# A change to a kernel

A Trainium2 kernel in raw Bass. Each change is traced through the code before it is run; then its result is given, and at the end why.

## The inputs

From the reference program:

~~~python
D_MODEL = 1024
BATCH = 1
SEQ = 256
DEPTH = 2
CTX_LEN = 256
GRID_W = 64
Q_BLOCK = 128
ROPE_THETA = 10000.0
EPS = 1e-6
MLA_HEADS = 6
MLA_Q_RANK = 256
MLA_KV_RANK = 128
MLA_NOPE = 64
MLA_ROPE = 32
MLA_V = 64
MLA_WIDTH = MLA_HEADS * MLA_V
GQA_HEADS = 6
GQA_KV_HEADS = 2
GQA_HEAD_DIM = 64
GQA_WIDTH = GQA_HEADS * GQA_HEAD_DIM
CONV_CH = 256
CONV_K = 31
MIX_WIDTH = MLA_WIDTH + GQA_WIDTH + CONV_CH
L_MLA_KV = 0
L_MLA_KR = L_MLA_KV + MLA_KV_RANK
L_GQA_K = L_MLA_KR + MLA_ROPE
L_GQA_V = L_GQA_K + GQA_KV_HEADS * GQA_HEAD_DIM
KV_COLS = L_GQA_V + GQA_KV_HEADS * GQA_HEAD_DIM
OFF_MLA_Q = 0
OFF_KV = OFF_MLA_Q + MLA_Q_RANK
OFF_GQA_Q = OFF_KV + KV_COLS
OFF_CONV = OFF_GQA_Q + GQA_WIDTH
OFF_GATE = OFF_CONV + 2 * CONV_CH
IN_COLS = OFF_GATE + MIX_WIDTH
N_MIXERS = 3
DA_HEADS = 8
DA_HEAD_DIM = 64
DA_V_DIM = 2 * DA_HEAD_DIM
ROPE_F = DA_HEAD_DIM // 4
FN_GROUPS = 8
FN_GROUP_DIM = D_MODEL // FN_GROUPS
HY_ORDER = 2
HY_EMB = 33
HY_BANDS = (HY_EMB - 1) // 2
def setup_inputs(seed=0):
    out = dict(first_inputs(seed))
    for name, value in second_inputs(seed + 1).items():
        if name != "x":
            out[name + "_2"] = value
    return out
def setup_inputs(seed=0):
    import zlib
    import numpy as np
    out = dict(_drawn_inputs(seed))
    spreads = {}
    factors = {'ctx': 3.001,
     'norm_w': 5.288,
     'b_mod': 4.539,
     'mla_q_norm': 7.526,
     'mla_kv_norm': 8.0,
     'gqa_q_norm': 8.0,
     'gqa_k_norm': 8.0,
     'conv_dw_b': 8.0,
     'conv_ln_w': 8.0,
     'conv_ln_b': 8.0,
     'conv_pw_b': 8.0,
     'norm1_g_2': 8.0,
     'norm2_g_2': 3.69,
     'attn_lq1_2': 5.543,
     'attn_lk1_2': 8.0,
     'attn_subln_g_2': 8.0,
     'fnet_b_o_2': 7.095,
     'final_g_2': 2.839}
    for name, (base, spread) in spreads.items():
        noise = np.random.default_rng([zlib.crc32(name.encode()), seed]).standard_normal(out[name].shape)
        drawn = base * np.exp(spread * noise) if base else spread * noise
        out[name] = __import__('jax').numpy.asarray(drawn.astype(out[name].dtype))
    for name, factor in factors.items():
        out[name] = (out[name] * factor).astype(out[name].dtype)
    return out
~~~

## The kernel

This version passes the check below. Parts that the changes do not touch are left out, as marked.

~~~python
from contextlib import ExitStack
import math
import numpy as np
import concourse.bass as bass
from concourse import mybir
F32 = mybir.dt.float32
F32R = mybir.dt.float32r
I32 = mybir.dt.int32
U32 = mybir.dt.uint32
ALU = mybir.AluOpType
ACT = mybir.ActivationFunctionType
AX_X = mybir.AxisListType.X
P = 128
D = 1024
KT = D // P
LAT = 256
TOK = 512
EPS = 1e-6
# ... lines 19 to 25 left out
ROW = LAT + 2 * PAD
# ... lines 27 to 30 left out
FF_TILES = D_FF // P
EXPERTS = 8
SLOTS = 128
OVER = 3
FAR = 4096.0
LAM_INIT = 0.8 - 0.6 * math.exp(0.0)
SLOT = 4096
RING = 4
FRONT_RING = 3
MOE_RING = 7
HALF = SLOT // 2
HI_RING = 3
FF_CHUNKS = D_FF // 512
R_NORM, R_N1, R_N2, R_FB, R_FINAL, R_FINAL2, R_C, R_BMOD, R_ADA, R_ALL = 0, 2, 4, 6, 7, 8, 9, 13, 19, 31
S_MQ, S_MKV, S_GQ, S_GK, S_DWB, S_LNW, S_LNB, S_PWB, S_SUB, S_ALL = 0, 4, 6, 8, 10, 14, 18, 22, 26, 27
T_ID, T_SEL, T_PART, T_RED, T_EPS, T_ROW, T_FRONT = 0, 128, 136, 137, 142, 143, 160
T_ONES, T_ROT, T_ROT32 = 160, 288, 416
T_COS, T_SIN, T_COS32, T_SIN32 = 448, 704, 960, 1216
T_DFT, T_DFTC, T_DFTS, T_IOTA, T_UPPER, T_ALL = 1472, 1728, 2240, 2752, 3008, 3136
# ... lines 50 to 99 left out
    def next(self):
        b, n = self.g % 8, self.g // 8
        self.g += 1
        return b, n
    def skip(self, n):
        self.g += n
# ... lines 106 to 135 left out
def build(nc, a, table, out, dumps=None):
    chunks = weight_chunks(a)
    index = {}
    for i, (name, _) in enumerate(chunks):
# ... lines 140 to 144 left out
    landed_at, earlier, total, loads = [], [], [0] * RING, [0] * RING
    for i, (_, parts) in enumerate(chunks):
# ... lines 147 to 151 left out
    with ExitStack() as ctx:
        def sb(name, shape, dt=F32):
            return ctx.enter_context(nc.sbuf_tensor(name, shape, dt))
        def sem(name):
            return ctx.enter_context(nc.semaphore(name))
        S_SCRATCH = 21400
        with ExitStack() as under:
            ring, H, modrow, scratch = [under.enter_context(nc.sbuf_tensor(name, shape, F32)) for name, shape in (
                ("ring", [P, RING * SLOT]), ("H", [P, KT, TOK]), ("modrow", [P, 2, 512]), ("scratch", [P, S_SCRATCH]))]
            X = under.enter_context(nc.sbuf_tensor("X", [P, KT, TOK], F32))
        ring_r, H_r, modrow_r, scratch_r = [sb(name, shape, F32R) for name, shape in (
            ("ring_r", [P, RING * SLOT]), ("H_r", [P, KT * TOK]), ("modrow_r", [P, KT, P]), ("scratch_r", [P, S_SCRATCH]))]
        X_r = sb("X_r", [P, KT, TOK], F32R)
        tab = sb("tab", [P, T_ALL])
        vec = sb("vec", [P, KT, 32])
        svec = sb("svec", [P, 32])
        taps = sb("taps", [P, 2, 2 * CONV_K])
        mod = [sb(f"mod{m}", [P, (24, 24, 48, 48)[m], 2]) for m in range(4)]
        cond = sb("cond", [P, 2, KT, 34])
        root = sb("root", [P, 4, 48])
# ... lines 172 to 179 left out
        nmax = sb("nmax", [P, 2, 2])
        rsum = sb("rsum", [P, 2, 2])
        rinv = sb("rinv", [P, 4, 2])
        def view(off, *shape, memory=scratch):
            n = int(np.prod(shape))
            assert off + n <= S_SCRATCH, (off, shape)
            v = memory[:, off:off + n]
            if len(shape) == 2:
                return v.rearrange("p (a b) -> p a b", a=shape[0])
            if len(shape) == 3:
                return v.rearrange("p (a b c) -> p a b c", a=shape[0], b=shape[1])
            return v
# ... lines 192 to 207 left out
        UP_FLAT = view(14848, 4 * ROW)
# ... lines 209 to 239 left out
        M0 = (MOE_RING - RING) * SLOT
        H2T = view(M0, 2, D)
# ... lines 242 to 257 stand in the diff
        MX = view(R0 + 16, 2, 8)
        IXF = view(R0 + 48, 2, 8)
        OH1 = view(R0 + 64, 2, 8)
        OH2 = view(R0 + 80, 2, 8)
        MASK = view(R0 + 96, 2, 8)
        GW = view(R0 + 112, 2, 8)
        DIF = view(R0 + 128, 2)
        EXD = view(R0 + 130, 2)
        G1 = view(R0 + 132, 2)
        G2 = view(R0 + 134, 2)
        POSM = view(R0 + 136, 2, 8)
        NMSK = view(R0 + 152, 2, 8)
        OVR = view(R0 + 168, 1)
# ... lines 271 to 276 stand in the diff
        ident = tab[:, T_ID:T_ID + P]
        ones = tab[:, T_ONES:T_ONES + P]
        rot = tab[:, T_ROT:T_ROT + P]
        rot32 = tab[64:96, T_ROT32:T_ROT32 + 32]
        cos, sin = tab[:, T_COS:T_COS + LAT], tab[:, T_SIN:T_SIN + LAT]
        cos32, sin32 = tab[64:96, T_COS32:T_COS32 + LAT], tab[64:96, T_SIN32:T_SIN32 + LAT]
        bank_ready = [sem(f"bank_ready{b}") for b in range(8)]
        bank_taken = [sem(f"bank_taken{b}") for b in range(8)]
        pass_ready = [sem(f"pass_ready{b}") for b in range(8)]
        pass_taken = [sem(f"pass_taken{b}") for b in range(8)]
# ... lines 287 to 300 left out
        squares_ready = sem("squares_ready")
        sums_ready = sem("sums_ready")
        seed_ready = sem("seed_ready")
# ... lines 304 to 326 left out
        list_ready = sem("list_ready")
        pick_ready = sem("pick_ready")
# ... lines 329 to 335 stand in the diff
        tokens_landed = sem("tokens_landed")
        slot_rows_ready = sem("slot_rows_ready")
        row_turn = sem("row_turn")
# ... lines 339 to 346 stand in the diff
            return TOK if l == 0 else LAT
        def streams(n):
# ... lines 349 to 372 left out
        def unit1(l, u):
            per = 4 if l == 0 else 2
# ... lines 375 to 380 left out
        def squares(i):
            if i == 5:
                return H[:, :, LAT:TOK]
            return view(6144 if i in (1, 2) else 10752 if i < 5 else 12288 if i < 7 else 2048, KT, TOK)
# ... lines 385 to 439 left out
        def raw1(n, memory):
            name, l, c0, c1 = HALVES1[n]
            s0, width = slots[index[name][l]] * SLOT, WIDTH1.get(name, 512)
            w = memory[:, s0:s0 + KT * width].rearrange("p (k n) -> p k n", k=KT)
            return w[:, 4 * c1:4 * c1 + 4, :] if c0 is None else w[:, :, c0:c1]
        def high1(n):
            name, l, c0, c1 = HALVES1[n]
            rows, width = (4, 512) if c0 is None else (KT, c1 - c0)
            o = FRONT_RING * SLOT + n % 2 * HALF
# ... lines 449 to 455 stand in the diff
            s, off = moe_slots[h // 2 % MOE_RING], h % 2 * HALF
            memory, s = (in_ring, s) if s < RING else (in_scratch, s - RING)
            return memory[:, s * SLOT + off:s * SLOT + off + HALF]
# ... lines 459 to 485 left out
        OUT = view(0, 2, D)
# ... lines 487 to 511 left out
        def _(sp):
            sp.dma_start(xin[:, 0:2, :], a["x"][0].rearrange("(t p) d -> p t d", p=P)).then_inc(x_landed, 16)
            sp.dma_start(xin[:, 2:4, :], a["ctx"][0].rearrange("(t p) d -> p t d", p=P)).then_inc(x_landed, 16)
            for i, (_, parts) in enumerate(chunks):
# ... lines 516 to 520 left out
                if i == len(FIRST) * 2 + 1:
                    sp.dma_start(tab[:, T_FRONT:T_ALL], table[:, T_FRONT:T_ALL]).then_inc(table_rest_landed, 16)
# ... lines 523 to 548 left out
        def _(pool):
            for dst, src in small_loads[1::2]:
                pool.dma_start(dst, src).then_inc(vectors2_landed, 16)
# ... lines 552 to 558 stand in the diff
                pool.dma_start(token_rows[1 + P * tt:1 + P * tt + P, :], H2T[:, tt, :]).then_inc(rows_stored, 16)
            pool.wait_ge(rows_stored, 32)
            pool.wait_ge(list_ready, 1)
            passes = pool.value_load(LIST[0:1, 12:13], min_val=EXPERTS, max_val=EXPERTS + OVER)
            with pool.Fori(0, passes) as j:
                pool.wait_ge(slot_rows_ready, j + 1)
                pool.sem_inc(row_turn, 1)
# ... lines 566 to 571 stand in the diff
            taken_chunks = [0]
            release = []
            counts = {"h": 0, "h hi": 0, "sums": 0, "roots": 0, "mixed": 0, "half": 0}
            def product(out_, w, x_, first, last):
                m = nc.tensor.matmul(out_, w, x_, start=first, stop=last)
                if release and not last:
                    m.then_inc(release.pop(0), 1)
                return m
# ... lines 580 to 582 left out
            def start():
                b, n = t.next()
                if n:
                    pe.wait_ge(bank_taken[b], n)
                return b, n
            def group(parts, out_of, paced=None):
# ... lines 589 to 593 left out
                m.then_inc(bank_ready[b], 1)
# ... lines 595 to 601 left out
            def transposes(parts):
                b, _ = start()
                for dst, src, n in parts(bank[b]):
                    m = nc.tensor.transpose(dst, src, ident[0:n, 0:n])
                m.then_inc(bank_ready[b], 1)
            row_turn = {}
# ... lines 608 to 987 left out
            for n, (name, half) in enumerate(FF_HALVES):
                pe.wait_ge(lo_ready, SPLIT1 + n + 1)
                hi, lo = ff_high(n), ff_half(n, ring_r)
                if name.startswith("w2"):
# ... lines 992 to 995 left out
                    for k in range(FF_TILES // 2):
                        kk = FF_TILES // 2 * half + k
# ... lines 998 to 1017 left out
            for g in range(KT):
# ... lines 1019 to 1024 left out
                last.then_inc(bank_ready[b], 1)
# ... lines 1026 to 1041 left out
            for k in range(KT):
# ... lines 1043 to 1045 left out
                if k == KT - 1:
                    last.then_inc(bank_ready[rb], 1)
            pe.wait_ge(bank_taken[rb], rn + 1)
            for tt in range(2):
                group([(HIDDEN[:, P * tt:P * tt + P], tab[:, T_SEL:T_SEL + EXPERTS])], lambda bk: bk[:, 0:EXPERTS])
            for i in range(4):
# ... lines 1052 to 1057 stand in the diff
            group([(ones, MASK[:, 0, :]), (upper, MASK[:, 1, :])], lambda bk: bk[:, 0:EXPERTS])
            group([(MASK[:, tt, :], tab[:, T_ONES:T_ONES + 1]) for tt in range(2)], lambda bk: bk[0:EXPERTS, 0:1])
            counted = t.g - 1
            def gather_half(half):
# ... lines 1062 to 1066 left out
                last.then_inc(pass_ready[5 + half], 1)
# ... lines 1068 to 1071 left out
            for b in (5, 6):
                pe.sem_inc(pass_taken[b], 1)
            for _ in range(HI_RING):
                pe.sem_inc(hi_used, 1)
            pe.wait_ge(pick_ready, 1)
            gather_half(0)
            for _ in range(RANK_SKIP):
                b, _ = start()
                pe.sem_inc(bank_ready[b], 1)
                pe.sem_inc(bank_taken[b], 1)
# ... lines 1082 to 1087 left out
            nc.tensor.matmul(bank[b][0:1, 0:OVER], tab[0:EXPERTS, T_PART:T_PART + 1], SELR[0:EXPERTS, :],
                             start=True, stop=True)
            nc.tensor.matmul(bank[b][0:1, 3:4], tab[0:EXPERTS, T_ONES:T_ONES + 1], OVR[0:EXPERTS, :],
# ... lines 1091 to 1097 stand in the diff
            def turn_gathered(j):
                pe.wait_ge(tokens_landed, j * 16 + 16)
                for half in range(2):
                    pe.wait_ge(pass_taken[5 + half], j + 2)
                    for k in range(4):
# ... lines 1103 to 1108 stand in the diff
                    h, _, kind, i, _ = next(halves)
                    assert (kind, i) == (kind_, i_)
# ... lines 1111 to 1113 left out
                    for bank_ in ((3, 4) if by_bank else (None,)):
# ... lines 1115 to 1119 left out
                        for n_, (b, x_, (row, c0), _) in enumerate(these):
                            ends = last and b not in [q[0] for q in these[n_ + 1:]]
                            m = product(bank[b][:, :], x_[0], lo[:, row, c0:c0 + 512], False, ends)
                            if ends:
                                m.then_inc(pass_ready[b], 1)
                    if kind == "w2" and not last:
                        m.then_inc(hi_used, 1)
                    else:
                        release.append(hi_used)
                def up(b, kind, i):
                    for half in range(2):
                        ks = range(4 * half, 4 * half + 4)
                        half_products(kind, i, [(b, (HE[:, kk, :], HE_LO[:, kk, :]), (kk % 4, 0), kk == 0)
# ... lines 1133 to 1151 stand in the diff
                    if i < FF_CHUNKS:
                        pe.wait_ge(pass_taken[0], j * 7 + (i + 1))
                        up(0, "w1", i)
# ... lines 1155 to 1161 stand in the diff
                        pe.wait_ge(pass_taken[7], j + 2)
                        for tt in range(2):
                            last = nc.tensor.matmul(bank[7][:, 0:1], PICK[:, 0, tt, :], tab[:, T_ROW + tt:T_ROW + tt + 1],
# ... lines 1165 to 1174 stand in the diff
                                turn_gathered(j)
                            half_products("w2", i - 1, [
                                (3 + half, [x_[:, (i - 1) % 2, 2 * wh + q, :] for x_ in (HT, HT_LO)],
                                 (q, 512 * half), i == 1 and wh == 0 and q == 0)
# ... lines 1179 to 1208 stand in the diff
            t = Turns()
            chained = [0]
            counts = {"scaled": 0}
            def link(ins):
                chained[0] += 1
                ins.then_inc(act_chain, 1)
                act.wait_ge(act_chain, chained[0])
            act.dma_start(tab[:, 0:T_FRONT], table[:, 0:T_FRONT]).then_inc(table_landed, 16)
            for dst, src in small_loads[::2]:
                act.dma_start(dst, src).then_inc(vectors_landed, 16)
            def take(func, dst, src, b, n, **kw):
                act.wait_ge(bank_ready[b], n + 1)
                nc.scalar.activation(dst, src, func, **kw).then_inc(bank_taken[b], 1)
            def mix_high(k, t0, t1, b, n):
                act.wait_ge(bank_taken[b], n + 1)
                nc.scalar.activation(H_HI[:, k, t0:t1], GATE[:, k, t0:t1], ACT.Copy).then_inc(mix_hi, 1)
            def copy_and_square(dst, dsq, src, b, n):
                act.wait_ge(bank_ready[b], n + 1)
                nc.scalar.activation(dst, src, ACT.Copy)
                nc.scalar.activation(dsq, src, ACT.Square).then_inc(bank_taken[b], 1)
# ... lines 1229 to 1232 left out
            def seed(columns):
                b, n = t.next()
                act.wait_ge(bank_ready[b], n + 1)
                nc.scalar.activation(root[:, 1, 0:columns], bank[b][:, 0:columns], ACT.Abs_reciprocal_sqrt,
                                     bias=tab[:, T_EPS:T_EPS + 1]).then_inc(seed_ready, 1)
            def square(i, k, written):
                n_tok = norm_params(i)[0]
                if written:
                    act.wait_ge(bank_taken[written[k][0]], written[k][1] + 1)
                nc.scalar.activation(squares(i)[:, k, 0:n_tok], X[:, k, 0:n_tok], ACT.Square).then_inc(squares_ready, 1)
# ... lines 1243 to 1247 left out
            def norm(i, written, ahead=lambda k: None, after_seed=lambda: None, between=lambda: None):
# ... lines 1249 to 1260 left out
                if i in (1, 3):
                    for s, t0, t1 in streams(n_tok):
                        for k in range(KT):
# ... lines 1264 to 1268 left out
                            nc.scalar.activation((HHI if i == 1 else HHI2)[:, k, t0:t1], H[:, k, t0:t1], ACT.Identity,
                                                 bias=mod[m][:, shift * KT + k, s:s + 1]).then_inc(h_hi_ready, 1)
# ... lines 1271 to 1339 left out
                def gates(half):
                    for j in (2 * half, 2 * half + 1):
                        b, n = t.next()
                        take(ACT.Silu, GATE[:, j, 0:nq], bank[b][:, 0:nq], b, n)
# ... lines 1344 to 1462 left out
            for what, u in attention_steps(2 * DA_HEADS, FILL[2]):
# ... lines 1464 to 1467 left out
                elif what == "exps":
                    for i, (b, n) in enumerate(score_turns[u]):
                        act.wait_ge(max_ready, 72 + 2 * u + i + 1)
                        nc.scalar.activation(PR2[:, u % 2, i, :], bank[b][:, :], ACT.Exp,
                                             bias=nmax[:, u % 2, i:i + 1], accum_out=rsum[:, u % 2, i:i + 1])\
# ... lines 1473 to 1476 left out
                elif what == "values":
# ... lines 1478 to 1483 left out
                    if u in (HEADS_AHEAD, 2 * DA_HEADS - 1):
                        act.wait_ge(bank_taken[b], n + 1)
                        units = slice(0, HEADS_AHEAD) if u == HEADS_AHEAD else slice(HEADS_AHEAD, 2 * DA_HEADS)
                        nc.scalar.activation(ssq[:, 1, units], ssq[:, 0, units], ACT.Abs_reciprocal_sqrt, scale=1.0 / P,
                                             bias=tab[:, T_EPS:T_EPS + 1]).then_inc(heads_seed, 1)
            for g in range(4):
                b, n = t.next()
                take(ACT.Identity, H[:, 2 * g:2 * g + 2, 0:LAT], bank[b][:, :].rearrange("p (h q) -> p h q", h=2), b, n,
                     scale=subg[:, 0:1])
# ... lines 1493 to 1497 left out
            for n, (name, half) in enumerate(FF_HALVES):
# ... lines 1499 to 1511 left out
                elif name.startswith("w3"):
                    used = [t.next(), t.next()]
                    for j, (b, bn) in enumerate(used):
                        act.wait_ge(bank_ready[b], bn + 1)
                        nc.scalar.activation(HID[:, n - 1 + j, :], bank[b][:, 0:LAT], ACT.Copy).then_inc(part_ready, 1)
# ... lines 1517 to 1530 left out
            for g in range(KT):
                b, n = t.next()
                if g % 2 == 0:
                    take(ACT.Copy, H[:, g, 0:LAT], bank[b][:, 0:LAT], b, n)
            norm(6, x_tiles())
            b, n = t.next()
            take(ACT.Copy, HIDDEN[:, 0:LAT], bank[b][:, 0:LAT], b, n)
            t.skip(2)
# ... lines 1539 to 1544 stand in the diff
            def split_high(j, i):
                if i % 2 == 0:
# ... lines 1547 to 1549 left out
                nc.scalar.activation(HI_PARTS[i % HI_RING], raw_half(i), ACT.Copy).then_inc(hi_ready, 1)
            split_high(0, 0)
            def tokens_high(turn):
                for half in range(2):
                    act.wait_ge(pass_ready[5 + half], turn)
                    nc.scalar.activation(HE[:, 4 * half:4 * half + 4, :],
# ... lines 1556 to 1561 stand in the diff
                for what, i in moe_events():
                    if what == "split":
                        split_high(j, i)
                    elif what == "tokens":
# ... lines 1566 to 1600 stand in the diff
            t = Turns()
            v = nc.vector
            chained = [0]
            counts = {"roots": 0, "rope": 0, "h hi": 0, "mixed": 0}
            mod_last = {}
            def link(ins):
                chained[0] += 1
                ins.then_inc(dve_chain, 1)
                dve.wait_ge(dve_chain, chained[0])
            def ready():
                b, n = t.next()
                dve.wait_ge(bank_ready[b], n + 1)
                return b, n
            def written(b, n):
                dve.wait_ge(bank_taken[b], n + 1)
# ... lines 1616 to 1623 left out
            def mod_add(m, part, turn):
                b, n = turn
                dve.wait_ge(bank_ready[b], n + 1)
# ... lines 1627 to 1633 left out
            def roots(columns):
                y, p_, r = (root[:, i, 0:columns] for i in range(1, 4))
# ... lines 1636 to 1642 left out
            def add_squares(i, k):
# ... lines 1644 to 1647 left out
                total = v.tensor_tensor(squares(i)[:, k, 0:n_tok], squares(i)[:, k, 0:n_tok],
# ... lines 1649 to 1653 left out
            def norm(i, x_written):
                n_tok, m, scale, shift, r = norm_params(i)
# ... lines 1656 to 2037 left out
            for s in range(RING, MOE_RING):
                dve.sem_inc(weights_used[s], 1)
# ... lines 2040 to 2051 left out
            for g in range(KT):
                if g % 2:
                    b, n = ready()
                    v.tensor_copy(H[:, g, 0:LAT], bank[b][:, 0:LAT]).then_inc(bank_taken[b], 1)
                else:
                    t.skip(1)
            x = residual(3, 2, LAT, None, 6)
            norm(6, x)
            iota = tab[:, T_IOTA:T_IOTA + 256]
            t.skip(1)
# ... lines 2062 to 2068 stand in the diff
            v.tensor_tensor(DIF, MX[:, :, 1], MX[:, :, 0], ALU.subtract).then_inc(diff_ready, 1)
            v.max_index(IXU[:, 0, :], MX[:, 0, :], LG[:, 0, :])
            link(v.max_index(IXU[:, 1, :], MX[:, 1, :], LG[:, 1, :]))
            link(v.tensor_copy(IXF, IXU[:, :, :]))
            for tt in range(2):
                v.tensor_scalar(OH1[:, tt, :], iota[:, 0:EXPERTS], IXF[:, tt, 0:1], None, ALU.is_equal)
                last = v.tensor_scalar(OH2[:, tt, :], iota[:, 0:EXPERTS], IXF[:, tt, 1:2], None, ALU.is_equal)
            link(last)
            v.tensor_tensor(MASK, OH1, OH2, ALU.add).then_inc(mask_ready, 1)
# ... lines 2078 to 2094 left out
            for tt in range(2):
                last = v.tensor_scalar(GW[:, tt, :], OH1[:, tt, :], G1[:, tt:tt + 1], None, ALU.mult)
            link(last)
            for tt in range(2):
                last = v.scalar_tensor_tensor(GW[:, tt, :], OH2[:, tt, :], G2[:, tt:tt + 1], GW[:, tt, :],
                                              ALU.mult, ALU.add)
            link(last)
# ... lines 2102 to 2107 stand in the diff
            written(b, n)
            v.tensor_scalar(SELR[0:EXPERTS, :], iota[0:EXPERTS, 0:OVER], RNK[0:EXPERTS, :], OVR[0:EXPERTS, :],
                            ALU.is_equal, ALU.mult).then_inc(sel_ready, 1)
            link(v.memset(LISTF[0:1, :], 0.0))
            v.tensor_copy(LISTF[0:1, 0:EXPERTS], iota[0:1, 0:EXPERTS])
            v.memset(LISTF[0:1, 16 + EXPERTS:16 + EXPERTS + OVER], float(SLOTS))
            def tokens_low(turn, halves=(0, 1)):
                for half in halves:
                    dve.wait_ge(tokens_hi_ready, turn * 2 + (half - 1))
                    ks = slice(4 * half, 4 * half + 4)
                    v.tensor_tensor(HE_LO[:, ks, :], bank[5 + half][:, :].rearrange("p (k s) -> p k s", k=4),
                                    HE[:, ks, :].bitcast(F32), ALU.subtract).then_inc(pass_taken[5 + half], 1)
# ... lines 2120 to 2127 left out
            def split_low(j, i):
                dve.wait_ge(hi_ready, j * HALVES + (SPLIT_BEFORE + i + 1))
                v.tensor_tensor(low_half(i), raw_half(i), HI_PARTS[i % HI_RING].bitcast(F32),
                                ALU.subtract).then_inc(lo_ready, 1)
            split_low(0, 0)
            dve.wait_ge(list_ready, 1)
            passes = dve.value_load(LIST[0:1, 12:13], min_val=EXPERTS, max_val=EXPERTS + OVER)
            def pick(e, off):
# ... lines 2136 to 2143 stand in the diff
                    if what == "split":
                        split_low(j, i)
                    elif what == "tokens":
# ... lines 2147 to 2162 stand in the diff
                        dve.wait_ge(hidden_hi_ready, j * 7 + (FF_TILES + i + 1))
                        v.tensor_tensor(HT_LO[:, i % 2, :, :],
# ... lines 2165 to 2207 stand in the diff
        'mla_w_ukv', 'gqa_q_norm', 'gqa_k_norm', 'conv_dw_w', 'conv_dw_b', 'conv_ln_w', 'conv_ln_b', 'conv_pw_w',
# ... lines 2209 to 2227 left out
~~~

## The check

Each version is built for the chip and then run in the instruction-level simulator with its race detector on. The run must end, and the outputs must be finite and agree with the reference within bounds. A version can fail by a data race, a semaphore race, a deadlock, NaN or inf, wrong values, a read of memory that it has not written, or a refusal by the build. The simulator fills memory that was never written with NaN and refuses most reads of bytes that still belong to an earlier tile. The race detector takes semaphore waits and drains, with what follows from them, as order. Queue order serves between TensorE's matmuls and transposes, except in the row-tile case below; on another engine it does not order a compute instruction's write after an earlier compute instruction's read, whatever the distance. It also counts as data races, when nothing orders them, two engines on one PSUM bank and 32-partition quadrant, reads included; two matmuls from different row tiles of one tiling mode into one bank and quadrant; and two Pool instructions in which different Q7 cores both read or both write the same 16 partitions, the cores being counted from each operand's start partition. A wait on an engine's compute instruction covers its earlier compute instructions. Most reads of SBUF or PSUM bytes last written under another tensor's name are refused, padding included.

## Change 1, to the kernel above

~~~diff
--- before.py
+++ after.py
@@ -242,16 +242,20 @@
         HE = view(M0 + 2048, KT, SLOTS, memory=scratch_r)
         HE_LO = modrow_r[:, :, :]
         PICK = view(M0 + 3072, 2, 2, P)
-        PLACE = view(M0 + 3584, LAT, memory=scratch_r)
-        slot_gate = sb("slot_gate", [P, 1])
+        slot_gate = sb("slot_gate", [P, 2])
         slot_row = sb("slot_row", [P, 1], I32)
+        result_row = sb("result_row", [P, 1], I32)
+        RESULT = H2T[:, 1, :]
+        result_rows = nc.dram_tensor("result_rows", (1 + 2 * LAT, D), F32).ap()
+        X_ROWS = X[:, :, LAT:TOK]
+        GATE_WIDE, FINAL_WIDE = X[:, 0:4, 0:LAT], X[:, 4:8, 0:LAT]
+        CHOSEN = view(4096, 2, 2, D)
         GATHERED = H2T[:, 0, :]
         token_rows = nc.dram_tensor("token_rows", (1 + LAT, D), F32).ap()
         SIL = cond[:, :, :, :].rearrange("p a b c -> p (a b c)")[:, 0:512]
         HIDDEN = view(M0 + 3840, 512)
         HT = view(M0 + 4352, 2, 4, SLOTS, memory=scratch_r)
         HT_LO = view(M0 + 5376, 2, 4, SLOTS, memory=scratch_r)
-        Y_HI, Y_LO = X_r[:, 0:4, LAT:TOK], X_r[:, 4:8, LAT:TOK]
         HI_PARTS = [H_r[:, 0:HALF], H_r[:, HALF:2 * HALF], view(M0 + 6400, HALF, memory=scratch_r)]
         R0 = M0 + 6400 + HALF
         LG = view(R0, 2, 8)
@@ -271,6 +275,8 @@
         RNK = view(R0 + 169, 1)
         SELR = view(R0 + 170, 3)
         LISTF = view(R0 + 173, 32)
+        RESULT_ROWS = view(R0 + 205, 2, 8)
+        RESULT_COL = view(R0 + 221, 2)
         IXU = sb("IXU", [P, 2, 8], U32)
         LIST = sb("LIST", [1, 32], I32)
         bank = [ctx.enter_context(nc.psum_tensor(f"bank{b}", [P, 512], F32)) for b in range(8)]
@@ -329,7 +335,6 @@
         hi_ready = sem("hi_ready")
         lo_ready = sem("lo_ready")
         hi_used = sem("hi_used")
-        y_hi_ready = sem("y_hi_ready")
         zeros_set = sem("zeros_set")
         zero_row_stored = sem("zero_row_stored")
         rows_stored = sem("rows_stored")
@@ -339,8 +344,13 @@
         tokens_hi_ready = sem("tokens_hi_ready")
         hidden_hi_ready = sem("hidden_hi_ready")
         moe_added = sem("moe_added")
-        final_scaled = sem("final_scaled")
+        result_stored = sem("result_stored")
+        wide_ready = sem("wide_ready")
+        wide_taken = sem("wide_taken")
+        chosen_landed = [sem(f"chosen_landed{tt}") for tt in range(2)]
+        sum_ready = sem("sum_ready")
         final_root = sem("final_root")
+        final_ready = sem("final_ready")
         stored = sem("stored")
         block = ctx.enter_context(nc.Block())
         def queries(l):
@@ -449,7 +459,6 @@
             return ring_r[:, o:o + rows * width].rearrange("p (k n) -> p k n", k=rows)
         SPLIT_BEFORE = SPLIT1 + len(FF_HALVES)
         RANK_SKIP = 0
-        COMBINED = ((2, 8, 8), (1, 8, 8), (3, 2, 2), (4, 2, 2))
         HALVES = 2 * len(moe_order())
         assert HALVES % HI_RING == 0 and len(moe_order()) % MOE_RING == 0
         def half_slot(h, in_ring, in_scratch):
@@ -552,7 +561,9 @@
             nc.gpsimd.memset(UP_FLAT, 0.0).then_inc(zeros_set, 1)
             pool.wait_ge(zeros_set, 1)
             pool.dma_start(token_rows[0:1, :], UP_FLAT[0:1, 0:D]).then_inc(zero_row_stored, 16)
+            pool.dma_start(result_rows[0:1, :], UP_FLAT[0:1, 0:D]).then_inc(result_stored, 16)
             pool.wait_ge(zero_row_stored, 16)
+            pool.wait_ge(result_stored, 16)
             nc.gpsimd.memset(UP_FLAT, 0.0).then_inc(pads_clear, 1)
             pool.wait_ge(pass_taken[7], 1)
             for tt in range(2):
@@ -566,6 +577,17 @@
                 pool.indirect_dma_start(GATHERED, None, token_rows[:, :],
                                         bass.IndirectOffsetOnAxis(ap=slot_row[:, 0:1], axis=0))\
                     .then_inc(tokens_landed, 16)
+                pool.wait_ge(pass_taken[4], j + 2)
+                pool.sem_inc(row_turn, 1)
+                pool.indirect_dma_start(result_rows[:, :],
+                                        bass.IndirectOffsetOnAxis(ap=result_row[:, 0:1], axis=0), RESULT, None)\
+                    .then_inc(result_stored, 16)
+            pool.wait_ge(result_stored, passes * 16 + 16)
+            pool.sem_inc(row_turn, 1)
+            for tt in range(2):
+                for choice in range(2):
+                    r = 1 + LAT * choice + P * tt
+                    pool.dma_start(CHOSEN[:, tt, choice, :], result_rows[r:r + P, :]).then_inc(chosen_landed[tt], 16)
         @block.tensor
         def _(pe):
             t = Turns()
@@ -1052,6 +1074,10 @@
                 tt, half = i // 2, i % 2
                 transposes(lambda bk: [(bk[:, P * k:P * k + P], H[:, 4 * half + k, P * tt:P * tt + P], P)
                                        for k in range(4)])
+            for i in range(4):
+                tt, half = i // 2, i % 2
+                transposes(lambda bk: [(bk[:, P * k:P * k + P], X[:, 4 * half + k, P * tt:P * tt + P], P)
+                                       for k in range(4)])
             pe.wait_ge(mask_ready, 1)
             upper = tab[:, T_UPPER:T_UPPER + P]
             group([(upper, MASK[:, 0, :])], lambda bk: bk[:, 0:EXPERTS])
@@ -1091,7 +1117,19 @@
                              start=True, stop=True).then_inc(bank_ready[b], 1)
             for g in range(t.g - 8, t.g):
                 pe.wait_ge(bank_taken[g % 8], g // 8 + 1)
-            for b in (0, 1, 2, 3, 4, 7):
+            for b in (2, 3, 4, 7):
+                pe.sem_inc(pass_taken[b], 1)
+            for i in range(4):
+                if i >= 2:
+                    pe.wait_ge(wide_taken, i - 1)
+                for k in range(4):
+                    kk = 4 * (i % 2) + k
+                    column = mod[3][:, 5 * KT + kk, 0:1] if i < 2 else vec[:, kk, R_FINAL2:R_FINAL2 + 1]
+                    last = nc.tensor.matmul(bank[i % 2][:, P * k:P * k + P], column.broadcast_to([P, P]), ident,
+                                            start=True, stop=True)
+                last.then_inc(wide_ready, 1)
+            pe.wait_ge(wide_taken, 4)
+            for b in (0, 1):
                 pe.sem_inc(pass_taken[b], 1)
             pe.wait_ge(list_ready, 1)
             passes = pe.value_load(LIST[0:1, 12:13], min_val=EXPERTS, max_val=EXPERTS + OVER)
@@ -1103,6 +1141,16 @@
                         f = P * (4 * half + k)
                         last = nc.tensor.transpose(bank[5 + half][:, P * k:P * k + P], GATHERED[:, f:f + P], ident)
                     last.then_inc(pass_ready[5 + half], 1)
+            def gates():
+                for c, of in enumerate(((1, lambda tt: tab[:, T_ONES:T_ONES + 1]),
+                                        (0, lambda tt: RESULT_COL[:, tt:tt + 1]))):
+                    for tt in range(2):
+                        last = nc.tensor.matmul(bank[7][:, c:c + 1], PICK[:, of[0], tt, :], of[1](tt),
+                                                start=tt == 0, stop=tt == 1)
+                        if release:
+                            last.then_inc(release.pop(0), 1)
+                last.then_inc(pass_ready[7], 1)
+            gates()
             with pe.Fori(0, passes) as j:
                 halves = iter(half_chunks())
                 def half_products(kind_, i_, parts, last, by_bank=False):
@@ -1133,19 +1181,12 @@
                                                 for kk in ks], half == 1)
                     release.append(weights_used[moe_slots[at[kind, i] % MOE_RING]])
                 def turn_hidden(i):
-                    pe.wait_ge(pass_taken[1], j * 8 + (i + 1))
-                    pe.wait_ge(pass_taken[2], j * 8 + i)
+                    pe.wait_ge(pass_taken[1], j * 7 + (i + 1))
+                    pe.wait_ge(pass_taken[2], j * 7 + i)
                     for q in range(4):
                         last = nc.tensor.transpose(bank[2][:, P * q:P * q + P], HIDDEN[:, P * q:P * q + P], ident)
                     last.then_inc(pass_ready[2], 1)
                 at = {c: n_ for n_, c in enumerate(moe_order())}
-                pe.wait_ge(pass_taken[7], j + 1)
-                for tt in range(2):
-                    nc.tensor.transpose(bank[7][:, P * tt:P * tt + P], PICK[:, 0, tt, :], ident)
-                for tt in range(2):
-                    last = nc.tensor.matmul(bank[7][:, LAT:LAT + 1], PICK[:, 1, tt, :], tab[:, T_ONES:T_ONES + 1],
-                                            start=tt == 0, stop=tt == 1)
-                last.then_inc(pass_ready[7], 1)
                 pe.wait_ge(pass_taken[5], j + 2)
                 pe.wait_ge(pass_taken[6], j + 2)
                 for i in range(FF_CHUNKS + 1):
@@ -1155,7 +1196,7 @@
                     if 0 < i < FF_CHUNKS:
                         turn_hidden(i)
                     if i < FF_CHUNKS:
-                        pe.wait_ge(pass_taken[1], j * 8 + (i + 1))
+                        pe.wait_ge(pass_taken[1], j * 7 + (i + 1))
                         up(1, "w3", i)
                     if i == 0:
                         pe.wait_ge(pick_ready, j + 2)
@@ -1165,10 +1206,10 @@
                                                     start=tt == 0, stop=tt == 1)
                         last.then_inc(pass_ready[7], 1)
                     if i:
-                        pe.wait_ge(pass_taken[2], j * 8 + (i + 1))
+                        pe.wait_ge(pass_taken[2], j * 7 + (i + 1))
                         if i == 1:
-                            pe.wait_ge(pass_taken[3], j * 2 + 1)
-                            pe.wait_ge(pass_taken[4], j * 2 + 1)
+                            pe.wait_ge(pass_taken[3], j + 1)
+                            pe.wait_ge(pass_taken[4], j + 1)
                         for wh in range(2):
                             if i == FF_CHUNKS - 1 and wh == 1:
                                 turn_hidden(FF_CHUNKS)
@@ -1179,30 +1220,9 @@
                                 for q in range(2) for half in range(2)], i == FF_CHUNKS and wh == 1,
                                 i == FF_CHUNKS and wh == 1)
                         release.append(weights_used[moe_slots[at["w2", i - 1] % MOE_RING]])
-                for n, (b, per, use) in enumerate(COMBINED):
-                    if n % 2 == 0:
-                        pe.wait_ge(pass_taken[3 + n // 2], j * 2 + 2)
-                    if b in (1, 2):
-                        pe.wait_ge(pass_taken[b], j * per + use)
-                    for kk in range(2):
-                        out_ = bank[b][:, LAT * kk:LAT * kk + LAT]
-                        product(out_, Y_HI[:, n, P * kk:P * kk + P], PLACE, True, False)
-                        last = product(out_, Y_LO[:, n, P * kk:P * kk + P], PLACE, False, True)
-                    last.then_inc(pass_ready[b], 1)
+                pe.wait_ge(pass_taken[7], j + 2)
+                gates()
                 assert not release
-            sum_banks = [start()[0] for _ in range(2)]
-            for k in range(KT):
-                pe.wait_ge(squares_ready, KT * 7 + k + 1)
-                for tt, b in enumerate(sum_banks):
-                    last = product(bank[b][:, 0:1], squares(7)[:, k, P * tt:P * tt + P], tab[:, T_RED:T_RED + 1],
-                                   k == 0, k == KT - 1)
-                    if k == KT - 1:
-                        last.then_inc(bank_ready[b], 1)
-            for i in range(4):
-                tt, half = i // 2, i % 2
-                pe.wait_ge(final_scaled, 4 * (half + 1))
-                transposes(lambda bk: [(bk[:, P * k:P * k + P], H[:, 4 * half + k, P * tt:P * tt + P], P)
-                                       for k in range(4)])
             turn_log["pe"] = t.g
         @block.scalar
         def _(act):
@@ -1539,6 +1559,9 @@
             for i in range(4):
                 b, n = t.next()
                 take(ACT.Copy, H2T[:, i // 2, 512 * (i % 2):512 * (i % 2) + 512], bank[b][:, :], b, n)
+            for i in range(4):
+                b, n = t.next()
+                take(ACT.Copy, X_ROWS[:, 2 * i:2 * i + 2, :], bank[b][:, :].rearrange("p (a c) -> p a c", a=2), b, n)
             act.wait_ge(diff_ready, 1)
             nc.scalar.activation(EXD, DIF, ACT.Exp).then_inc(expdiff_ready, 1)
             t.skip(2 + 1 + RANK_SKIP + 1 + 1)
@@ -1556,6 +1579,12 @@
                                          bank[5 + half][:, :].rearrange("p (k s) -> p k s", k=4),
                                          ACT.Copy).then_inc(tokens_hi_ready, 1)
             tokens_high(1)
+            for i in range(4):
+                wide = (GATE_WIDE, FINAL_WIDE)[i // 2]
+                act.wait_ge(wide_ready, i + 1)
+                nc.scalar.activation(wide[:, 2 * (i % 2):2 * (i % 2) + 2, :],
+                                     bank[i % 2][:, :].rearrange("p (a c) -> p a c", a=2),
+                                     ACT.Copy).then_inc(wide_taken, 1)
             act.wait_ge(list_ready, 1)
             passes = act.value_load(LIST[0:1, 12:13], min_val=EXPERTS, max_val=EXPERTS + OVER)
             with act.Fori(0, passes) as j:
@@ -1566,35 +1595,27 @@
                         tokens_high(j + 2)
                     elif what == "silu":
                         act.wait_ge(pass_ready[0], j * 7 + (i + 1))
-                        act.wait_ge(pass_taken[1], j * 8 + (i + 1))
+                        act.wait_ge(pass_taken[1], j * 7 + (i + 1))
                         nc.scalar.activation(SIL, bank[0][:, :], ACT.Silu).then_inc(pass_taken[0], 1)
                     elif what == "hidden":
-                        act.wait_ge(pass_ready[2], j * 8 + (i + 1))
+                        act.wait_ge(pass_ready[2], j * 7 + (i + 1))
                         nc.scalar.activation(HT[:, i % 2, :, :],
                                              bank[2][:, :].rearrange("p (k s) -> p k s", k=4),
                                              ACT.Copy).then_inc(hidden_hi_ready, 1)
-                for half in range(2):
-                    act.wait_ge(pass_ready[3 + half], j * 2 + 1)
-                    nc.scalar.activation(Y_HI[:, 2 * half:2 * half + 2, :],
-                                         bank[3 + half][:, :].rearrange("p (a b) -> p a b", a=2), ACT.Identity,
-                                         scale=slot_gate[:, 0:1]).then_inc(y_hi_ready, 1)
-            act.wait_ge(moe_added, 1)
-            for k in range(KT):
-                square(7, k, None)
             for tt in range(2):
-                b, n = t.next()
-                act.wait_ge(bank_ready[b], n + 1)
-                nc.scalar.activation(root[:, 1, tt:tt + 1], bank[b][:, 0:1], ACT.Abs_reciprocal_sqrt,
-                                     bias=tab[:, T_EPS:T_EPS + 1]).then_inc(seed_ready, 1)
-            act.wait_ge(final_root, 1)
-            for i in range(4):
-                b, n = t.next()
-                if i % 2 == 0:
-                    take(ACT.Identity, OUT[:, i // 2, 0:512], bank[b][:, :], b, n, scale=root[:, 3, i // 2:i // 2 + 1])
-            for g in range(t.g - 4, t.g):
-                act.wait_ge(bank_taken[g % 8], g // 8 + 1)
-            act.dma_start(out[0].rearrange("(t p) d -> p t d", p=P), OUT).then_inc(stored, 16)
-            act.wait_ge(stored, 16)
+                act.wait_ge(sum_ready, tt + 1)
+                nc.scalar.activation(OUT[:, tt, :], CHOSEN[:, tt, 0, :], ACT.Square, accum_out=root[:, 0, tt:tt + 1])\
+                    .then_inc(squares_ready, 1)
+                act.wait_ge(squares_ready, KT * 7 + tt + 1)
+                nc.scalar.activation(root[:, 1, tt:tt + 1], root[:, 0, tt:tt + 1], ACT.Abs_reciprocal_sqrt,
+                                     scale=1.0 / D, bias=tab[:, T_EPS:T_EPS + 1]).then_inc(seed_ready, 1)
+            for tt in range(2):
+                act.wait_ge(final_root, tt + 1)
+                nc.scalar.activation(OUT[:, tt, 0:512], CHOSEN[:, tt, 1, 0:512], ACT.Identity,
+                                     scale=root[:, 3, tt:tt + 1]).then_inc(final_ready, 1)
+                act.wait_ge(final_ready, 2 * tt + 2)
+                act.dma_start(out[0, P * tt:P * tt + P, :], OUT[:, tt, :]).then_inc(stored, 16)
+            act.wait_ge(stored, 32)
             turn_log["act"] = t.g
         @block.vector
         def _(dve):
@@ -2062,7 +2083,7 @@
             for tt in range(2):
                 b, n = ready()
                 v.tensor_copy(LG[:, tt, :], bank[b][:, 0:EXPERTS]).then_inc(bank_taken[b], 1)
-            t.skip(4)
+            t.skip(8)
             written(b, n)
             v.max(MX[:, 0, :], LG[:, 0, :])
             link(v.max(MX[:, 1, :], LG[:, 1, :]))
@@ -2102,6 +2123,11 @@
             for tt in range(2):
                 v.tensor_scalar(PICK[:, 1, tt, :], iota[:, 0:P], POSM[:, tt, 0:1], GW[:, tt, 0:1],
                                 ALU.is_equal, ALU.mult)
+            for tt in range(2):
+                last = v.tensor_scalar(RESULT_ROWS[:, tt, :], OH2[:, tt, :], float(LAT),
+                                       tab[:, T_ROW + tt:T_ROW + tt + 1], ALU.mult, ALU.add)
+            link(last)
+            v.tensor_copy(RESULT_COL, RESULT_ROWS[:, :, 0])
             t.skip(RANK_SKIP)
             b, n = ready()
             v.tensor_copy(RNK[0:EXPERTS, :], bank[b][0:EXPERTS, 0:1]).then_inc(bank_taken[b], 1)
@@ -2136,8 +2162,10 @@
                 for tt in range(2):
                     col = POSM[:, tt, bass.ds(e, 1)]
                     v.tensor_scalar(PICK[:, 0, tt, :], tab[:, bass.ds(off + T_IOTA, P)], col, None, ALU.is_equal)
-                    last = v.tensor_scalar(PICK[:, 1, tt, :], tab[:, bass.ds(off + T_IOTA, P)], col,
-                                           GW[:, tt, bass.ds(e, 1)], ALU.is_equal, ALU.mult)
+                    v.tensor_scalar(PICK[:, 1, tt, :], tab[:, bass.ds(off + T_IOTA, P)], col,
+                                    GW[:, tt, bass.ds(e, 1)], ALU.is_equal, ALU.mult)
+                for tt in range(2):
+                    last = v.tensor_copy(RESULT_COL[:, tt:tt + 1], RESULT_ROWS[:, tt, bass.ds(e, 1)])
                 last.then_inc(pick_ready, 1)
             with dve.Fori(0, passes) as j:
                 for what, i in moe_events():
@@ -2147,16 +2175,18 @@
                         tokens_low(j + 2)
                     elif what == "gates":
                         dve.wait_ge(pass_ready[7], j * 2 + 1)
-                        v.tensor_copy(slot_gate[:, :], bank[7][:, LAT:LAT + 1])
-                        v.tensor_copy(PLACE, bank[7][:, 0:LAT]).then_inc(pass_taken[7], 1)
+                        dve.wait_ge(pass_taken[4], j + 1)
+                        v.tensor_copy(slot_gate[:, :], bank[7][:, 0:2]).then_inc(pass_taken[7], 1)
                         e = dve.value_load(LIST[0:1, bass.ds(j + 1, 1)], min_val=0, max_val=EXPERTS - 1)
                         off = dve.value_load(LIST[0:1, bass.ds(j + 17, 1)], min_val=0, max_val=SLOTS)
                         pick(e, off)
                     elif what == "rows":
                         dve.wait_ge(pass_ready[7], j * 2 + 2)
                         v.tensor_copy(slot_row[:, :], bank[7][:, 0:1]).then_inc(slot_rows_ready, 1)
+                        dve.wait_ge(result_stored, j * 16 + 16)
+                        v.tensor_copy(result_row[:, :], slot_gate[:, 1:2])
                     elif what == "multiply":
-                        dve.wait_ge(pass_ready[1], j * 8 + (i + 1))
+                        dve.wait_ge(pass_ready[1], j * 7 + (i + 1))
                         dve.wait_ge(pass_taken[0], j * 7 + (i + 2))
                         v.tensor_tensor(HIDDEN, SIL, bank[1][:, :], ALU.mult).then_inc(pass_taken[1], 1)
                     elif what == "hidden":
@@ -2165,43 +2195,27 @@
                                         bank[2][:, :].rearrange("p (k s) -> p k s", k=4),
                                         HT[:, i % 2, :, :].bitcast(F32), ALU.subtract).then_inc(pass_taken[2], 1)
                 for half in range(2):
-                    dve.wait_ge(y_hi_ready, j * 2 + (half + 1))
-                    v.scalar_tensor_tensor(Y_LO[:, 2 * half:2 * half + 2, :],
-                                           bank[3 + half][:, :].rearrange("p (a b) -> p a b", a=2), slot_gate[:, 0:1],
-                                           Y_HI[:, 2 * half:2 * half + 2, :].bitcast(F32), ALU.mult, ALU.subtract)\
+                    dve.wait_ge(pass_ready[3 + half], j + 1)
+                    v.scalar_tensor_tensor(RESULT[:, 512 * half:512 * half + 512].rearrange("p (a c) -> p a c", a=2),
+                                           bank[3 + half][:, :].rearrange("p (a c) -> p a c", a=2), slot_gate[:, 0:1],
+                                           GATE_WIDE[:, 2 * half:2 * half + 2, :], ALU.mult, ALU.mult)\
                         .then_inc(pass_taken[3 + half], 1)
-                dve.wait_ge(pass_taken[4], j * 2 + 1)
-                for n_, (b, per, use) in enumerate(COMBINED):
-                    dve.wait_ge(pass_ready[b], j * per + use)
-                    for kk in range(2):
-                        k = 2 * n_ + kk
-                        last = v.scalar_tensor_tensor(X[:, k, 0:LAT], bank[b][:, LAT * kk:LAT * kk + LAT],
-                                                      mod[3][:, 5 * KT + k, 0:1], X[:, k, 0:LAT], ALU.mult, ALU.add)
-                    last.then_inc(pass_taken[b], 1)
-            link(v.memset(nmax[:, :, :], 0.0))
-            v.memset(nmax[:, :, :], 0.0).then_inc(moe_added, 1)
-            dve.wait_ge(moe_added, 1)
-            for k in range(KT):
-                v.tensor_scalar(H[:, k, 0:LAT], X[:, k, 0:LAT], vec[:, k, R_FINAL2:R_FINAL2 + 1], None, ALU.mult)\
-                    .then_inc(final_scaled, 1)
-            y, p_, r = (root[:, i, 0:2] for i in range(1, 4))
-            sum_turns = [ready() for _ in range(2)]
-            dve.wait_ge(seed_ready, counts["roots"] + 2)
-            link(v.scalar_tensor_tensor(p_, y, -0.5, y, ALU.mult, ALU.mult))
-            for tt, (b, n) in enumerate(sum_turns):
-                v.scalar_tensor_tensor(p_[:, tt:tt + 1], bank[b][:, 0:1], EPS, p_[:, tt:tt + 1], ALU.add, ALU.mult)\
-                    .then_inc(bank_taken[b], 1)
-            for b, n in sum_turns:
-                written(b, n)
-            v.scalar_tensor_tensor(r, p_, 1.5, y, ALU.add, ALU.mult).then_inc(final_root, 1)
-            dve.wait_ge(final_root, 1)
-            for i in range(4):
-                if i % 2:
-                    b, n = ready()
-                    v.tensor_scalar(OUT[:, i // 2, 512:1024], bank[b][:, :], r[:, i // 2:i // 2 + 1], None, ALU.mult)\
-                        .then_inc(bank_taken[b], 1)
-                else:
-                    t.skip(1)
+            wide = "p (a c) -> p a c"
+            for tt in range(2):
+                total, scaled = (CHOSEN[:, tt, i, :].rearrange(wide, a=4) for i in range(2))
+                dve.wait_ge(chosen_landed[tt], 32)
+                link(v.tensor_tensor(total, total, scaled, ALU.add))
+                v.tensor_tensor(total, total, X_ROWS[:, 4 * tt:4 * tt + 4, :], ALU.add).then_inc(sum_ready, 1)
+                dve.wait_ge(sum_ready, tt + 1)
+                v.tensor_tensor(scaled, total, FINAL_WIDE, ALU.mult).then_inc(moe_added, 1)
+            for tt in range(2):
+                dve.wait_ge(seed_ready, counts["roots"] + tt + 1)
+                mean, y, p_, r = (root[:, i, tt:tt + 1] for i in range(4))
+                link(v.scalar_tensor_tensor(p_, y, -0.5 / D, y, ALU.mult, ALU.mult))
+                link(v.scalar_tensor_tensor(p_, mean, D * EPS, p_, ALU.add, ALU.mult))
+                v.scalar_tensor_tensor(r, p_, 1.5, y, ALU.add, ALU.mult).then_inc(final_root, 1)
+                dve.wait_ge(final_root, tt + 1)
+                v.tensor_scalar(OUT[:, tt, 512:D], CHOSEN[:, tt, 1, 512:D], r, None, ALU.mult).then_inc(final_ready, 1)
             turn_log["dve"] = t.g
         assert len(set(turn_log.values())) == 1, turn_log
 _INS = ['x', 'c', 'ctx', 'c_ctx', 'norm_w', 'w_mod', 'b_mod', 'w_in', 'mla_q_norm', 'mla_w_uq', 'mla_kv_norm',
~~~

### Trace

1. Hunks in order.
- Views: PLACE, Y_HI, Y_LO go. `slot_gate` becomes [P,2]; `result_row`, RESULT (H2T row 1), DRAM `result_rows`, X_ROWS, GATE_WIDE, FINAL_WIDE (in X) and CHOSEN (scratch 4096..8192) come in.
- RESULT_ROWS and RESULT_COL at R0+205 and R0+221; COMBINED goes.
- Semaphores: `y_hi_ready` and `final_scaled` leave; seven names arrive.
- Pool: zero row, one scatter per pass, four closing loads.
- PE: four X transposes, wide matmuls on banks 0 and 1, `gates()` on bank 7, no combine; counts 8→7 and 2→1 per pass.
- ACT: X_ROWS copies, wide copies, new ending.
- DVE: `t.skip(8)`, RESULT_ROWS, result write, new ending.

2. Space: M0 = 3·4096 = 12288 and R0 = 12288+6400+2048 = 20736. RESULT_COL ends at 20736+223 = 20959, below 21400. CHOSEN is one ring slot of scratch, and OUT (0..2048) lies in another. The new sb tensors add a few bytes; lines 172 to 179 are left out, so no total is formed.

3. Turns: PE adds 4 `transposes`, ACT takes 4, DVE skips 8 instead of 4, so all logs gain 4. The closing removals (2 sums, 4 transposes) go from all three engines. The shift moves the rank and select turns by four banks, against banks 5 and 6 held by `gather_half`. The starting turn number and lines 1082 to 1087 are left out, so this stays undecided.

4. H2T copies are at turns g0..g0+3, while PE's loop before `pass_taken[7]` waits on the last eight turns only. Those include ACT's X_ROWS takes, and a wait on ACT's later instruction covers its earlier ones. The token-row store behind `pass_taken[7]` is therefore ordered.

5. Wide matmuls: stationary is a column broadcast to [P,P], moving is ident, so out[m,n] = col[n]. Bank i%2 is reused at i=2 behind `wide_taken` 1 and at i=3 behind 2; PE waits for 4 before releasing banks 0 and 1. ACT overwrites X[:, :, 0:LAT] after `wide_ready`, which follows the X transposes in PE order. DVE reads GATE_WIDE after `pass_ready[3]`, which follows `wide_taken` 4. All of these are written and read under X. Closed.

6. Is RESULT_COL written before the first `gates()`? The DVE copy precedes the RNK copy, which raises `bank_taken`; PE waits for that turn. At pass j the closing `gates()` uses pick j+2, waited at i==0. `pick` overwrites PICK only after `pass_ready[7]` reaches j*2+1. Ordered.

7. Bank 7 at the end of pass j: `pe.wait_ge(pass_taken[7], j + 2)` was already met before the rows matmul, so it does not cover DVE's `slot_row` read. `turn_gathered(j)` waits `tokens_landed`, whose gather followed `slot_rows_ready`, raised by that read. This closes it. `pass_ready[7]` runs 1 (gates), 2 (rows), 3 (gates): DVE waits 1, 2, then 3 at j=1.

8. Pass counts. `pass_taken[1]` starts at 1 and gains 7 per pass; PE's last wait in pass 0, `turn_hidden(7)`, needs 8 and finds 1+7. At j=1, i=0 the wait is 8. `pass_taken[2]` has i=1 needing 1, then 2 after hidden 0. `pass_taken[3]` and `[4]` need j+1, with one start and one per pass. `release` holds at most `hi_used` and `weights_used` at the closing `gates()`, and the first two matmuls take them, so the assert holds.

9. Scatter: Pool waits `pass_taken[4]` j+2, so RESULT is complete. DVE rewrites `result_row` and RESULT in pass j+1 only after `result_stored` reaches 32 at j=1, i.e. scatter 0 finished. Only one scatter is in flight. Empty slots all name row 0; the DMA page of the Trainium skill says a repeated scatter index keeps one writer's data, and row 0 is never read back. Each token's two choices land in rows 1..256 and 257..512. `slot_gate` is rewritten after `pass_taken[4]` j+1, and its read into `result_row` is separated from its write by PE's wait on `pass_taken[7]`. No cycle: the gather's `slot_rows_ready` is raised before DVE waits for the scatter.

10. Closing loads: Pool waits `passes * 16 + 16`, the full total. CHOSEN's old slot readers finished before the last `pass_taken[4]`. DVE waits 32 per tile, the sum of both loads. Sums: total is linked, then X_ROWS is added behind `sum_ready`; ACT squares into OUT; `squares_ready` KT*7+tt+1 matches the old base. The root is p = (sum + D·eps)·(−0.5/D)·y², r = (p+1.5)·y, correct. The `scaled` write has no direct wait, but the later `link` calls on DVE cover it, and `final_root` covers ACT's read.

11. `final_ready`. ACT, trip tt=0: wait `final_root` 1, activation into OUT[:,0,0:512] raising `final_ready`, then `act.wait_ge(final_ready, 2 * tt + 2)`, value 2, then the DMA of OUT[:,0,:]. DVE: at tt=0 raises `final_ready` once, and then goes on to tt=1. Does DVE's tt=1 need anything from ACT's tt=0 output? It waits `seed_ready` counts+2, and both seeds come from ACT's earlier loop, before the final one. It then runs its links, raises `final_root` to 2, waits on that itself, and its `tensor_scalar` raises `final_ready` again. So value 2 can come from DVE tt=0 plus DVE tt=1, with ACT's own activation still unfinished.

12. Does anything else hold the store? ACT issues the activation before its wait, but issue is not completion, and no other wait on it precedes `act.dma_start(out[0, P * tt:...` . The DMA could read OUT[:,0,0:512] before it is written. The wait for 2 has two sets of increments that can satisfy it: {ACT 0, DVE 0} and {DVE 0, DVE 1}. At tt=1 the value 4 is the full total, so that wait is sound.

13. Weighing: the pass loop's renumbered counts and the scatter hold on the printed lines. The bank shift in step 3 is undecided. The certain structural fault is the shared `final_ready`, whose wait for 2 can be met by different increments from two unordered engines. The unguarded OUT read is its consequence. Forecast: the race detector should report a semaphore race on that wait; a data-race report on OUT is the runner-up.

Verdict before the run: it fails with a semaphore race (chance of passing: 8 in 100).

### Result

The version failed with a semaphore race.

~~~text
SemaphoreRace: DVE (I-12504) increments semaphore 205:final_ready from 2 to 3 and is not ordered after Activation (I-9596)'s wait for it >= 2, which can be met by Activation (I-9594) (incremented it to 2) and also by this update: on hardware the wait may pass after either.
~~~

## Trying a fix

Steps 11 and 12 found it. I-9596 is the ACT wait of value 2, met in this run by I-9594. I-12504, which raises `final_ready` from 2 to 3, is the second tile's DVE increment. Each tile needs a semaphore of its own, awaited at its full total.

~~~diff
--- before.py
+++ after.py
@@ -351,5 +351,5 @@
         sum_ready = sem("sum_ready")
         final_root = sem("final_root")
-        final_ready = sem("final_ready")
+        final_ready = [sem(f"final_ready{tt}") for tt in range(2)]
         stored = sem("stored")
         block = ctx.enter_context(nc.Block())
@@ -1613,6 +1613,6 @@
                 act.wait_ge(final_root, tt + 1)
                 nc.scalar.activation(OUT[:, tt, 0:512], CHOSEN[:, tt, 1, 0:512], ACT.Identity,
-                                     scale=root[:, 3, tt:tt + 1]).then_inc(final_ready, 1)
-                act.wait_ge(final_ready, 2 * tt + 2)
+                                     scale=root[:, 3, tt:tt + 1]).then_inc(final_ready[tt], 1)
+                act.wait_ge(final_ready[tt], 2)
                 act.dma_start(out[0, P * tt:P * tt + P, :], OUT[:, tt, :]).then_inc(stored, 16)
             act.wait_ge(stored, 32)
@@ -2216,5 +2216,5 @@
                 v.scalar_tensor_tensor(r, p_, 1.5, y, ALU.add, ALU.mult).then_inc(final_root, 1)
                 dve.wait_ge(final_root, tt + 1)
-                v.tensor_scalar(OUT[:, tt, 512:D], CHOSEN[:, tt, 1, 512:D], r, None, ALU.mult).then_inc(final_ready, 1)
+                v.tensor_scalar(OUT[:, tt, 512:D], CHOSEN[:, tt, 1, 512:D], r, None, ALU.mult).then_inc(final_ready[tt], 1)
             turn_log["dve"] = t.g
         assert len(set(turn_log.values())) == 1, turn_log
~~~

Each `final_ready[tt]` gets exactly one ACT and one DVE increment, so the wait for 2 needs both halves of that OUT row before its store. No wait depends on the other tile, so no cycle arises. One more semaphore is used; the message's index 205 likely leaves room under 256. The remaining risk is a value error or a race that this failure hid, since the closing arithmetic and stores had not been compared. Chance of passing: 85 in 100.

The patched version passed the check.

The run confirms that the patched version passes the check; it was not run on a chip. The patch cures the fault: each wait for 2 is now the full total, no order beyond the intended one is added, and nothing of the change is given up. "Each tile needs a semaphore of its own" is too strict: a semaphore for each engine, awaited at `tt + 1`, would meet the rule too. "No wait depends on the other tile" is true of the waits on `final_ready` but not of every wait: at `tt = 1`, `act.wait_ge(final_root, tt + 1)` counts both tiles' increments. "Likely leaves room" guessed at left-out semaphores.

## Why change 1 failed

The rule behind the message: an increment that a wait did not count is safe when ordered after the wait, or after the increments that it counted. DVE's second one was ordered after DVE's first, but neither after ACT's first nor after the wait.

Before the change, ACT's store waited on `bank_taken` of each of the last four turns, whose four different banks gave every half of OUT a count of its own.

A chip can be harmed. The Trainium skill's architecture overview says that engines run in parallel and synchronize only through semaphores; by the Trainium skill's PSUM page, an increment attached to an engine instruction fires when that instruction completes. Were DVE to finish both trips first, the store could read OUT columns 0 to 511 while they still hold the squares that ACT wrote there. How likely that timing is was not measured.

The trace in hindsight. The forecast was right. Steps 11 and 12 decided it, with the reported semaphore and wait.

Step 12's "two sets of increments" counts the sets that reach exactly 2, and is right.

Step 13's "certain structural fault" is borne out. The patched version's pass settles step 3's doubt for the simulator: the bank shift there raises no fault. Step 10 is false in "X_ROWS is added behind `sum_ready`": that add follows the `link` and itself raises `sum_ready`; the order it concludes still holds.

To carry over. When several producers fill, in equal increments, the count that a wait names, check each increment that the wait does not count: it must be ordered after the wait, or after the increments that the wait counts. If it is ordered after neither, add that order, or give each producer, or each use, its own semaphore.
